# A change to a kernel

A Trainium2 kernel in Tile for eight cores. Each change is traced through the code before it is run; then its result is given, and at the end why.

## The inputs

From the reference program:

~~~python
D_MODEL = 1024
BATCH = 1
SEQ = 2048
DEPTH = 1
DN_HEADS = 4
DN_HEAD_DIM = 128
DN_WIDTH = DN_HEADS * DN_HEAD_DIM
DN_QKV_WIDTH = 3 * DN_WIDTH
DN_CONV = 4
DN_CHUNK = 64
SWA_HEADS = 8
SWA_KV_HEADS = 2
SWA_HEAD_DIM = 64
SWA_GROUP = SWA_HEADS // SWA_KV_HEADS
SWA_WIDTH = SWA_HEADS * SWA_HEAD_DIM
SWA_KV_WIDTH = SWA_KV_HEADS * SWA_HEAD_DIM
WINDOW = 128
SWA_BLOCK = 128
REL_BUCKETS = 32
REL_MAX_DIST = 128
N_BRANCHES = 2
D_FF = ((8 * D_MODEL // 3 + 255) // 256) * 256
D_IN = DN_QKV_WIDTH + DN_WIDTH + 2 * DN_HEADS + SWA_WIDTH + 2 * SWA_KV_WIDTH + N_BRANCHES * D_MODEL
EPS = 1e-6
kernel_name = "hybrid_gdn_swa_gated_merge"
_drawn_inputs = setup_float32
def setup_float32(seed: int = 0) -> dict:
    key = jax.random.key(0)
    ks = jax.random.split(key, 20)
    f32 = jnp.float32
    L = DEPTH
    def nrm(k, shape, scale):
        return jax.random.normal(k, shape, f32) * scale
    dt = jnp.exp(jax.random.uniform(ks[5], (L, DN_HEADS), f32, math.log(1e-3), math.log(1e-1)))
    return {
        "x": nrm(ks[0], (BATCH, SEQ, D_MODEL), 1.0),
        "attn_norm": 1.0 + nrm(ks[1], (L, D_MODEL), 0.02),
        "w_in": nrm(ks[2], (L, D_MODEL, D_IN), D_MODEL ** -0.5),
        "dn_conv": nrm(ks[3], (L, DN_CONV, DN_QKV_WIDTH), DN_CONV ** -0.5),
        "dn_a_log": jnp.log(jax.random.uniform(ks[4], (L, DN_HEADS), f32, 1.0, 16.0)),
        "dn_dt_bias": dt + jnp.log(-jnp.expm1(-dt)),
        "dn_out_norm": 1.0 + nrm(ks[6], (L, DN_HEAD_DIM), 0.02),
        "swa_q_norm": 1.0 + nrm(ks[7], (L, SWA_HEAD_DIM), 0.02),
        "swa_k_norm": 1.0 + nrm(ks[8], (L, SWA_HEAD_DIM), 0.02),
        "swa_sinks": nrm(ks[9], (L, SWA_HEADS), 0.5),
        "rel_bias": nrm(ks[10], (REL_BUCKETS, SWA_HEADS), 0.1),
        "w_branch_dn": nrm(ks[11], (L, DN_WIDTH, D_MODEL), DN_WIDTH ** -0.5),
        "w_branch_swa": nrm(ks[12], (L, SWA_WIDTH, D_MODEL), SWA_WIDTH ** -0.5),
        "w_out": nrm(ks[13], (L, D_MODEL, D_MODEL), D_MODEL ** -0.5),
        "ffn_norm": 1.0 + nrm(ks[14], (L, D_MODEL), 0.02),
        "w_gate": nrm(ks[15], (L, D_MODEL, D_FF), D_MODEL ** -0.5),
        "w_up": nrm(ks[16], (L, D_MODEL, D_FF), D_MODEL ** -0.5),
        "w_down": nrm(ks[17], (L, D_FF, D_MODEL), D_FF ** -0.5),
    }
def setup_float32(seed=0):
    import zlib
    import numpy as np
    out = dict(_drawn_inputs(seed))
    spreads = {}
    factors = {'attn_norm': 4.384,
     'dn_out_norm': 8.0,
     'swa_q_norm': 8.0,
     'swa_k_norm': 8.0,
     'swa_sinks': 200.0,
     'rel_bias': 24.277,
     'ffn_norm': 13.859}
    for name, (base, spread) in spreads.items():
        noise = np.random.default_rng([zlib.crc32(name.encode()), seed]).standard_normal(out[name].shape)
        drawn = base * np.exp(spread * noise) if base else spread * noise
        out[name] = __import__('jax').numpy.asarray(drawn.astype(out[name].dtype))
    for name, factor in factors.items():
        out[name] = (out[name] * factor).astype(out[name].dtype)
    return out
def setup_inputs():
    return {k: jnp.asarray(v).astype(jnp.bfloat16) for k, v in setup_float32(0).items()}
~~~

## The kernel

This version passes the check below. Parts that the changes do not touch are left out, as marked.

~~~python
import math
import numpy as np
import concourse.bass as bass
from concourse import mybir
F32 = mybir.dt.float32
BF = mybir.dt.bfloat16
I32 = mybir.dt.int32
AF = mybir.ActivationFunctionType
ALU = mybir.AluOpType
AX = mybir.AxisListType
NEG = -1.0e30
GROUPS = [list(range(8))]
NFT = 22
WB = 6
def input_shard_spec():
    return {}
def _bucket(dist):
    n = np.maximum(dist, 0)
    nf = np.maximum(n, 1).astype(np.float32)
    large = 16 + (np.log(nf / np.float32(16)) / np.float32(math.log(128 / 16)) * np.float32(16)).astype(np.int32)
    return np.where(n < 16, n, np.minimum(large, 31))
def _consts():
    i = np.arange(128)
    r, c = i[:, None], i[None, :]
    blk = lambda n: ((r // n) == (c // n)).astype(np.float32)
    ident = np.eye(128, dtype=np.float32)
    u_incl = (r <= c).astype(np.float32)
    m_incl = np.where(r <= c, 0.0, NEG).astype(np.float32)
    m_strict = np.where(r < c, 0.0, NEG).astype(np.float32)
    f32 = np.concatenate([ident, u_incl, m_incl, m_strict], axis=1)
    bm = np.concatenate([blk(16), blk(32) - blk(16), blk(64) - blk(32), blk(128) - blk(64), ident[::-1]], axis=1)
    one = np.zeros((32, 384), np.float32)
# ... lines 33 to 37 left out
    for k in range(8):
        per[k, k] = 1.0
        per[k, 8] = 1.0 if k > 0 else 0.0
        per[k, 9] = 0.0 if k > 0 else NEG
    return f32, bm, one, row, per
def kernel(tc, ins, outs):
    nc = tc.nc
    out = outs[0]
    V, A, P, T = nc.vector, nc.scalar, nc.gpsimd, nc.tensor
# ... lines 47 to 53 left out
    w_in = ins["w_in"]
    pid = nc.partition_id()
    from contextlib import ExitStack
    with ExitStack() as es:
        cst = es.enter_context(tc.sbuf_pool(name="cst", bufs=1))
        wp = es.enter_context(tc.sbuf_pool(name="wp", bufs=1))
        sb = es.enter_context(tc.sbuf_pool(name="sb", bufs=1))
        tmp = es.enter_context(tc.sbuf_pool(name="tmp", bufs=2))
        dram = es.enter_context(tc.tile_pool(name="dram", bufs=1, space=bass.MemoryType.DRAM))
# ... lines 63 to 65 left out
        def big(name, shape=None, dt=F32):
            return pbig.tile(shape or [128, 512], dt, name=name, tag="big")
        def dnp(name, shape=None, dt=F32):
            return pdn.tile(shape or [128, 512], dt, name=name, tag="dn")
        def attp(name, shape=None, dt=F32):
            return patt.tile(shape or [128, 512], dt, name=name, tag="att")
        xs = sb.tile([128, 3, 1024], BF, name="xs")
        start = (pid * 256 + 1920) % 2048
        nc.sync.dma_start(
            out=xs[:, 1:3, :], in_=x[0, bass.ds(pid * 256, 256), :].rearrange("(t p) d -> p t d", p=128)
        )
        nc.sync.dma_start(out=xs[:, 0, :], in_=x[0, bass.ds(start, 128), :])
        gB = cst.tile([128, 1024], BF, name="gB")
        P.dma_start(out=gB[:], in_=ins["attn_norm"][0:1, :].partition_broadcast(128))
        gB2 = cst.tile([128, 1024], BF, name="gB2")
        def wtile(src, c0, n, name):
            t = wp.tile([128, 8, n], BF, name=name, tag="w" if n > 8 else "wba", bufs=WB if n > 8 else 1)
            nc.sync.dma_start(out=t[:], in_=src[0, :, c0 : c0 + n].rearrange("(k p) c -> p k c", p=128))
            return t
        w_ba = wtile(w_in, 2048, 8, "w_ba")
        w_k = wtile(w_in, 512, 512, "w_k")
        w_v = wtile(w_in, 1024, 512, "w_v")
        w_q = wtile(w_in, 0, 512, "w_q")
        kf32 = cst.tile([128, 512], F32, name="kf32")
        P.dma_start(out=kf32[:], in_=t_f32[:, :])
# ... lines 91 to 94 left out
        per = cst.tile([128, 16], F32, name="per")
        P.dma_start(out=per[:], in_=t_per[bass.ds(pid, 1), :].partition_broadcast(128))
        ident = cst.tile([128, 128], BF, name="ident")
        V.tensor_copy(out=ident[:], in_=idf)
        small = cst.tile([64, 128], BF, name="small")
# ... lines 100 to 102 left out
        P.dma_start(out=small[48:49, :], in_=ins["dn_out_norm"][0:1, :])
# ... lines 104 to 106 left out
        hd = cst.tile([128, 16], BF, name="hd")
        P.dma_start(out=hd[:, 0:4], in_=ins["dn_a_log"][0:1, :].partition_broadcast(128))
        P.dma_start(out=hd[:, 4:8], in_=ins["dn_dt_bias"][0:1, :].partition_broadcast(128))
        P.dma_start(out=hd[:, 8:16], in_=ins["swa_sinks"][0:1, :].partition_broadcast(128))
        bm = cst.tile([128, 5, 128], BF, name="bm")
        P.dma_start(out=bm[:], in_=t_bm[:, :].rearrange("p (m c) -> p m c", m=5))
        P.dma_start(out=gB2[:], in_=ins["ffn_norm"][0:1, :].partition_broadcast(128))
        pst = dnp("pst", [128, 64], BF)
        T.transpose(pst[:, 0:51], small[0:51, :], ident[0:51, 0:51])
        colv = cst.tile([128, 64], F32, name="colv")
        V.tensor_copy(out=colv[:, 0:51], in_=pst[:, 0:51])
        hdf = cst.tile([128, 16], F32, name="hdf")
        V.tensor_copy(out=hdf[:], in_=hd[:])
        kg = cst.tile([128, 1], F32, name="kg")
        V.tensor_scalar(out=kg[:], in0=colv[:, 49:50], scalar1=colv[:, 50:51], scalar2=0.125, op0=ALU.mult, op1=ALU.mult)
        eps = cst.tile([128, 1], F32, name="eps")
        V.memset(eps[:], 1e-6)
        onec = cst.tile([128, 1], BF, name="onec")
        V.memset(onec[:], 1.0)
        def rsqrt(o, v, n, nm):
            yi = tmp.tile([128, n], I32, name=f"yi_{nm}", tag=f"yi{n}")
            V.tensor_scalar(
                out=yi[:], in0=v.bitcast(I32), scalar1=-0.5, scalar2=1597463007.0, op0=ALU.mult, op1=ALU.add
            )
            y = yi[:].bitcast(F32)
            for it in range(2):
                t = tmp.tile([128, n], F32, name=f"nt_{nm}{it}", tag=f"nt{n}")
                V.tensor_tensor(out=t[:], in0=y, in1=y, op=ALU.mult)
                V.scalar_tensor_tensor(out=t[:], in0=t[:], scalar=-0.5, in1=v, op0=ALU.mult, op1=ALU.mult)
                dst = o if it == 1 else y
                V.scalar_tensor_tensor(out=dst, in0=t[:], scalar=1.5, in1=y, op0=ALU.add, op1=ALU.mult)
        ss = sb.tile([128, 3], F32, name="ss")
        rstd = sb.tile([128, 3], F32, name="rstd")
        for t in range(3):
            junk = tmp.tile([128, 1024], BF, name=f"junk{t}", tag="xn", bufs=3)
            A.activation(out=junk[:], in_=xs[:, t, :], func=AF.Square, accum_out=ss[:, t : t + 1])
        V.tensor_scalar(out=ss[:], in0=ss[:], scalar1=1.0 / 1024, scalar2=1e-6, op0=ALU.mult, op1=ALU.add)
        rsqrt(rstd[:], ss[:], 3, "x")
        V.tensor_scalar(out=rstd[:, 0:1], in0=rstd[:, 0:1], scalar1=per[:, 8:9], scalar2=None, op0=ALU.mult)
        hT = sb.tile([128, 8, 384], BF, name="hT", tag="hT")
        for t in (1, 2, 0):
            xn = tmp.tile([128, 1024], BF, name=f"xn{t}", tag="xn", bufs=3)
            V.scalar_tensor_tensor(
                out=xn[:], in0=xs[:, t, :], scalar=rstd[:, t : t + 1], in1=gB[:], op0=ALU.mult, op1=ALU.mult
            )
            pt = big(f"pxt{t}", [128, 8, 128], BF)
            for k in range(8):
                T.transpose(pt[:, k, :], xn[:, k * 128 : k * 128 + 128], ident[:])
# ... lines 155 to 164 left out
        ab = sb.tile([128, 2, 8], F32, name="ab")
        V.tensor_scalar(out=ab[:, :, 0:4], in0=pba[:, :, 0:4], scalar1=-1.0, scalar2=None, op0=ALU.mult)
        for t in range(2):
            V.tensor_tensor(out=ab[:, t, 4:8], in0=pba[:, t, 4:8], in1=hdf[:, 4:8], op=ALU.add)
        sp = sb.tile([128, 2, 8], F32, name="sp")
        V.tensor_scalar(out=sp[:], in0=ab[:], scalar1=-1.0, scalar2=None, op0=ALU.mult)
        V.tensor_tensor(out=sp[:], in0=sp[:], in1=ab[:], op=ALU.min)
        A.activation(out=sp[:], in_=sp[:], func=AF.Exp)
        A.activation(out=sp[:], in_=sp[:], func=AF.Ln, bias=1.0)
        V.scalar_tensor_tensor(out=sp[:], in0=ab[:], scalar=0.0, in1=sp[:], op0=ALU.max, op1=ALU.add)
        nea = sb.tile([128, 4], F32, name="nea")
        A.activation(out=nea[:], in_=hdf[:, 0:4], func=AF.Exp)
        gneg = sb.tile([128, 2, 4], F32, name="gneg")
# ... lines 178 to 182 left out
        def conv_part(nm, w, base, order):
            dst = sb.tile([128, 4, 256], BF, name=f"{nm}T", tag="dD" if nm == "v" else f"{nm}T")
            raw[nm] = dst
            for h in order:
                ct = base + h
                ps = big(f"pc_{nm}{h}")
                for k in range(8):
                    T.matmul(
                        ps[:, 0:259], lhsT=w[:, k, h * 128 : h * 128 + 128], rhs=hT[:, k, 125:384], start=k == 0, stop=k == 7
                    )
                acc = tmp.tile([128, 256], F32, name=f"acc_{nm}{h}", tag="acc", bufs=4)
# ... lines 194 to 199 left out
                A.activation(out=dst[:, h, :], in_=acc[:], func=AF.Silu)
            return dst
        kT = conv_part("k", w_k, 4, range(4))
        vT = conv_part("v", w_v, 8, range(4))
        qT = conv_part("q", w_q, 0, range(4))
        sz = sb.tile([128, 2, 512], BF, name="sz")
        for t in range(2):
            ps = big(f"pz{t}")
            for k in range(8):
                T.matmul(ps[:], lhsT=hT[:, k, 128 + t * 128 : 256 + t * 128], rhs=w_z[:, k, :], start=k == 0, stop=k == 7)
            A.activation(out=sz[:, t, :], in_=ps[:], func=AF.Silu)
        ksq = tmp.tile([128, 4, 256], BF, name="ksq", tag="xn", bufs=3)
        V.tensor_tensor(out=ksq[:], in0=kT[:], in1=kT[:], op=ALU.mult)
        pss = dnp("pss", [128, 2, 4])
        for t in range(2):
            for h in range(4):
                T.matmul(
                    pss[:, t, h : h + 1], lhsT=ksq[:, h, t * 128 : t * 128 + 128], rhs=onec[:], start=True, stop=True
                )
        lnk = sb.tile([128, 2, 4], F32, name="lnk")
        A.activation(out=lnk[:], in_=pss[:], func=AF.Ln, bias=eps[:])
        V.tensor_scalar(out=lnk[:], in0=lnk[:], scalar1=-0.5, scalar2=None, op0=ALU.mult)
        lna = sb.tile([128, 2, 4], F32, name="lna")
        V.scalar_tensor_tensor(out=lna[:], in0=sp[:, :, 0:4], scalar=-0.5, in1=lnk[:], op0=ALU.mult, op1=ALU.add)
        sbeta = sb.tile([128, 2, 4], F32, name="sbeta")
        A.activation(out=sbeta[:], in_=sp[:, :, 0:4], func=AF.Exp, scale=-0.5)
        pgc = dnp("pgc", [128, 2, 4])
        T.matmul(pgc[:], lhsT=uinc, rhs=gneg[:], start=True, stop=True)
        gc = sb.tile([128, 2, 4], F32, name="gc")
        V.tensor_copy(out=gc[:], in_=pgc[:])
        s_kbe = sb.tile([128, 2, 4], F32, name="s_kbe")
        V.tensor_tensor(out=s_kbe[:], in0=lna[:], in1=gc[:], op=ALU.add)
        A.activation(out=s_kbe[:], in_=s_kbe[:], func=AF.Exp)
        e1s = sb.tile([128, 2, 4], F32, name="e1s")
        V.tensor_tensor(out=e1s[:], in0=lna[:], in1=gc[:], op=ALU.subtract)
        e2s = sb.tile([128, 2, 4], F32, name="e2s")
        V.tensor_tensor(out=e2s[:], in0=lnk[:], in1=gc[:], op=ALU.subtract)
        egc = sb.tile([128, 2, 4, 128], BF, name="egc")
        egl = sb.tile([128, 2, 4], F32, name="egl")
        s_kd = sb.tile([128, 2, 4], F32, name="s_kd")
        E1 = sb.tile([128, 2, 4, 128], BF, name="E1", tag="dA")
        E2 = sb.tile([128, 2, 4, 128], BF, name="E2")
        rhs = sb.tile([128, 2, 4, 256], BF, name="rhs")
        kd = sb.tile([128, 2, 4, 128], BF, name="kd")
        Bm = sb.tile([128, 2, 4, 128], BF, name="Bm", tag="dB")
        Am = sb.tile([128, 2, 4, 128], BF, name="Am", tag="dC")
        qkT = sb.tile([128, 2, 4, 128], BF, name="qkT")
        uw = sb.tile([128, 2, 4, 256], BF, name="uw")
        gB_l = sb.tile([128, 2, 4, 128], F32, name="gB_l", tag="L4", bufs=2)
        V.tensor_copy(out=gB_l[:], in_=gneg[:].unsqueeze(3).to_broadcast([128, 2, 4, 128]))
        aB_l = sb.tile([128, 2, 4, 128], F32, name="aB_l", tag="L4", bufs=2)
        V.tensor_copy(out=aB_l[:], in_=lna[:].unsqueeze(3).to_broadcast([128, 2, 4, 128]))
        bch = lambda ap, n: ap.unsqueeze(2).to_broadcast([128, 4, n])
        for t in range(2):
            ts = slice(t * 128, t * 128 + 128)
            pg = dnp(f"pg{t}", [128, 4, 128])
            for h in range(4):
                T.matmul(pg[:, h, :], lhsT=gB_l[:, t, h, :], rhs=uinc, start=True, stop=True)
            gcB = tmp.tile([128, 4, 128], F32, name=f"gcB{t}", tag="f2k", bufs=4)
            V.tensor_copy(out=gcB[:], in_=pg[:])
            A.activation(out=egc[:, t], in_=gcB[:], func=AF.Exp)
            A.activation(out=egl[:, t, :], in_=gcB[:, :, 127], func=AF.Exp)
            V.tensor_tensor(out=s_kd[:, t, :], in0=e2s[:, t, :], in1=gcB[:, :, 127], op=ALU.add)
            A.activation(out=s_kd[:, t, :], in_=s_kd[:, t, :], func=AF.Exp)
            pa = dnp(f"pa{t}", [128, 4, 128])
            for h in range(4):
                T.matmul(pa[:, h, :], lhsT=aB_l[:, t, h, :], rhs=idf, start=True, stop=True)
            x1 = tmp.tile([128, 4, 128], F32, name=f"x1{t}", tag="f2k", bufs=4)
            x2_ = tmp.tile([128, 4, 128], F32, name=f"x2{t}", tag="f2k", bufs=4)
            for h in range(4):
                V.scalar_tensor_tensor(
                    out=x1[:, h, :], in0=gcB[:, h, :], scalar=e1s[:, t, h : h + 1], in1=mstr, op0=ALU.add, op1=ALU.add
                )
                V.scalar_tensor_tensor(
                    out=x2_[:, h, :], in0=gcB[:, h, :], scalar=e2s[:, t, h : h + 1], in1=minc, op0=ALU.add, op1=ALU.add
                )
            V.tensor_tensor(out=x1[:], in0=x1[:], in1=pa[:], op=ALU.add)
            A.activation(out=E1[:, t], in_=x1[:], func=AF.Exp)
            A.activation(out=E2[:, t], in_=x2_[:], func=AF.Exp)
            pk = dnp(f"pk{t}", [128, 4, 128], BF)
            for h in range(4):
                T.transpose(pk[:, h, :], kT[:, h, ts], ident[:])
            V.tensor_tensor(out=rhs[:, t, :, 128:256], in0=pk[:], in1=bch(s_kbe[:, t, :], 128), op=ALU.mult)
            V.tensor_tensor(out=kd[:, t], in0=pk[:], in1=bch(s_kd[:, t, :], 128), op=ALU.mult)
            pv = dnp(f"pv{t}", [128, 4, 128], BF)
            for h in range(4):
                T.transpose(pv[:, h, :], vT[:, h, ts], ident[:])
            V.tensor_tensor(out=rhs[:, t, :, 0:128], in0=pv[:], in1=bch(sbeta[:, t, :], 128), op=ALU.mult)
            pgr = dnp(f"pgr{t}", [128, 4, 128])
            for h in range(4):
                T.matmul(pgr[:, h, :], lhsT=kT[:, h, ts], rhs=kT[:, h, ts], start=True, stop=True)
            V.tensor_tensor(out=Bm[:, t], in0=pgr[:], in1=E1[:, t], op=ALU.mult)
            pat = dnp(f"pat{t}", [128, 4, 128], BF)
            for h in range(4):
                T.transpose(pat[:, h, :], Bm[:, t, h, :], ident[:])
            A.activation(out=Am[:, t], in_=pat[:], func=AF.Copy)
        mk = lambda i: bm[:, i, :].unsqueeze(1).to_broadcast([128, 4, 128])
        idb = ident[:].unsqueeze(1).to_broadcast([128, 4, 128])
        def dt_(nm, t):
            return tmp.tile([128, 4, 128], BF, name=f"{nm}{t}", tag="inv", bufs=16)
        def mm4(ps, l, r):
            for h in range(4):
                T.matmul(ps[:, h, :], lhsT=l[:, h, :], rhs=r[:, h, :], start=True, stop=True)
        Yf = {}
        for t in range(2):
            Bp, Ap = dt_("B0", t), dt_("A0", t)
            V.tensor_tensor(out=Bp[:], in0=Bm[:, t], in1=mk(0), op=ALU.mult)
            P.tensor_tensor(out=Ap[:], in0=Am[:, t], in1=mk(0), op=ALU.mult)
            Y, X = dt_("Y0", t), dt_("X0", t)
            V.tensor_tensor(out=Y[:], in0=idb, in1=Bp[:], op=ALU.subtract)
            P.tensor_tensor(out=X[:], in0=idb, in1=Ap[:], op=ALU.subtract)
            for s in range(3):
                pB = dnp(f"pB{t}{s}", [128, 4, 128])
                mm4(pB, Ap, Bp)
                pA = dnp(f"pA{t}{s}", [128, 4, 128])
                mm4(pA, Bp, Ap)
                Bn, An = dt_(f"B{s + 1}", t), dt_(f"A{s + 1}", t)
                V.tensor_copy(out=Bn[:], in_=pB[:])
                A.activation(out=An[:], in_=pA[:], func=AF.Copy)
                pY = dnp(f"pY{t}{s}", [128, 4, 128])
                mm4(pY, An, Y)
                pX = dnp(f"pX{t}{s}", [128, 4, 128])
                mm4(pX, Bn, X)
                Yn, Xn = dt_(f"Y{s + 1}", t), dt_(f"X{s + 1}", t)
                V.tensor_tensor(out=Yn[:], in0=pY[:], in1=Y[:], op=ALU.add)
                V.tensor_tensor(out=Xn[:], in0=pX[:], in1=X[:], op=ALU.add)
                Y, X, Bp, Ap = Yn, Xn, Bn, An
            for s in range(1, 4):
# ... lines 328 to 331 left out
                Z = dt_("Z", t)
# ... lines 333 to 337 left out
                if s < 3:
# ... lines 339 to 341 left out
                    W = dt_("W", t)
# ... lines 343 to 347 left out
                    X = Xn
                Y = Yn
            Yf[t] = Y
            for hp in range(2):
# ... lines 352 to 355 left out
                V.tensor_tensor(
                    out=uw[:, t, hp * 2 : hp * 2 + 2, :], in0=pu[:],
                    in1=sbeta[:, t, hp * 2 : hp * 2 + 2].unsqueeze(2).to_broadcast([128, 2, 256]), op=ALU.mult,
                )
        MT = sb.tile([128, 2, 4, 128], BF, name="MT")
        M1 = sb.tile([128, 4, 128], BF, name="M1")
        N1 = sb.tile([128, 4, 128], BF, name="N1")
        snd = sb.tile([128, 2, 4, 128], BF, name="snd")
        for t in range(2):
            pm = dnp(f"pm{t}", [128, 4, 128])
            for h in range(4):
                T.matmul(pm[:, h, :], lhsT=uw[:, t, h, 128:256], rhs=kd[:, t, h, :], start=True, stop=True)
            for h in range(4):
                V.scalar_tensor_tensor(
# ... lines 370 to 372 left out
        for h in range(4):
            T.matmul(pm1[:, h, :], lhsT=kd[:, 0, h, :], rhs=uw[:, 0, h, 128:256], start=True, stop=True)
        for h in range(4):
            V.scalar_tensor_tensor(
# ... lines 377 to 379 left out
        for h in range(4):
            T.matmul(pn1[:, h, :], lhsT=kd[:, 0, h, :], rhs=uw[:, 0, h, 0:128], start=True, stop=True)
        A.activation(out=N1[:], in_=pn1[:], func=AF.Copy)
        pnt = dnp("pnt", [128, 4, 128])
        for h in range(4):
            T.matmul(pnt[:, h, :], lhsT=MT[:, 1, h, :], rhs=N1[:, h, :], start=True, stop=False)
            T.matmul(pnt[:, h, :], lhsT=kd[:, 1, h, :], rhs=uw[:, 1, h, 0:128], start=False, stop=True)
        A.activation(out=snd[:, 0], in_=pnt[:], func=AF.Copy)
        pmt = dnp("pmt", [128, 4, 128])
        for h in range(4):
            T.matmul(pmt[:, h, :], lhsT=M1[:, h, :], rhs=MT[:, 1, h, :], start=True, stop=True)
        V.tensor_copy(out=snd[:, 1], in_=pmt[:])
        every = sb.tile([128, 8, 1024], BF, name="every", tag="LA")
        with tc.collective(replica_groups=GROUPS, shared_outs=[every[:]], sems=1) as cc:
            (recv,) = cc.sems
            inc = cc.remote_dma_broadcast_einops(
                every[:], snd[:].rearrange("p a h c -> p (a h c)"), remote_sem=recv, repeat="R p f -> S p R f"
            )
            cc.wait_inc(recv, inc, acquire=[every[:]])
        ev = lambda r, a, h: every[:, r, a * 512 + h * 128 : a * 512 + h * 128 + 128]
        qsq = tmp.tile([128, 4, 256], BF, name="qsq", tag="xn", bufs=3)
        V.tensor_tensor(out=qsq[:], in0=qT[:], in1=qT[:], op=ALU.mult)
# ... lines 402 to 407 left out
        qss = sb.tile([128, 2, 4], F32, name="qss")
        rqs = sb.tile([128, 2, 4], F32, name="rqs")
        V.tensor_scalar(out=qss[:], in0=psq[:], scalar1=128.0, scalar2=128e-6, op0=ALU.mult, op1=ALU.add)
        rsqrt(rqs[:], qss[:], 8, "q") if False else None
        rq2 = sb.tile([128, 8], F32, name="rq2")
        rsqrt(rq2[:], qss[:].rearrange("p a b -> p (a b)"), 8, "q")
        QeT = sb.tile([128, 2, 4, 128], BF, name="QeT", tag="dA")
        for t in range(2):
            ts = slice(t * 128, t * 128 + 128)
            pq = dnp(f"pq{t}", [128, 4, 128])
            for h in range(4):
                T.matmul(pq[:, h, :], lhsT=kT[:, h, ts], rhs=qT[:, h, ts], start=True, stop=True)
            V.tensor_tensor(out=qkT[:, t], in0=pq[:], in1=E2[:, t], op=ALU.mult)
            qg = tmp.tile([128, 4, 128], BF, name=f"qg{t}", tag="t1k", bufs=8)
            P.tensor_tensor(out=qg[:], in0=qT[:, :, ts], in1=egc[:, t], op=ALU.mult)
            pe = dnp(f"pe{t}", [128, 4, 128])
            for h in range(4):
                T.matmul(pe[:, h, :], lhsT=uw[:, t, h, 128:256], rhs=qkT[:, t, h, :], start=True, stop=True)
            V.tensor_tensor(out=QeT[:, t], in0=qg[:], in1=pe[:], op=ALU.subtract)
        one = cst.tile([32, 384], BF, name="one")
        P.dma_start(out=one[:], in_=t_one[:, :])
        relb = cst.tile([32, 8], BF, name="relb")
        P.dma_start(out=relb[:], in_=ins["rel_bias"][:, :])
        rowm = cst.tile([8, 384], F32, name="rowm")
        P.dma_start(out=rowm[:], in_=t_row[:, :])
        pb = attp("pb", [8, 384])
        T.matmul(pb[:], lhsT=relb[:], rhs=one[:], start=True, stop=True)
        brow = cst.tile([8, 384], BF, name="brow")
        V.tensor_tensor(out=brow[:], in0=pb[:], in1=rowm[:], op=ALU.add)
        dbias = dram.tile([8, 384], BF, name="dbias")
        P.dma_start(out=dbias[:], in_=brow[:])
        biasA = sb.tile([128, 8, 256], BF, name="biasA", tag="b4", bufs=2)
        src = dbias[:]
        biasR = sb.tile([128, 8, 256], BF, name="biasR", tag="sqm")
        P.dma_start(out=biasR[:], in_=bass.AP(src.tensor, src.offset, [[1, 128], [384, 8], [1, 256]]))
        for c in range(4):
            pj = attp(f"pj{c}", [128, 2, 256])
            T.matmul(pj[:], lhsT=bm[:, 4, :], rhs=biasR[:, 2 * c : 2 * c + 2, :], start=True, stop=True)
            V.tensor_copy(out=biasA[:, 2 * c : 2 * c + 2, :], in_=pj[:])
        biasB = sb.tile([128, 8, 256], BF, name="biasB", tag="b4", bufs=2)
        V.tensor_scalar(out=biasB[:, :, 0:128], in0=biasA[:, :, 0:128], scalar1=per[:, 9:10], scalar2=None, op0=ALU.add)
        V.tensor_copy(out=biasB[:, :, 128:256], in_=biasA[:, :, 128:256])
        v_sb = sb.tile([128, 3, 128], BF, name="v_sb")
        kTz = sb.tile([128, 2, 2, 384], BF, name="kTz")
        P.memset(kTz[:], 0.0)
        sst = sb.tile([128, 22], F32, name="sst")
        srs = sb.tile([128, 22], F32, name="srs")
        sk_r = sb.tile([128, 3, 128], F32, name="sk_r")
        for t in (1, 2, 0):
            ps = big(f"pskv{t}")
            for k in range(8):
                T.matmul(ps[:, 0:256], lhsT=hT[:, k, t * 128 : t * 128 + 128], rhs=w_skv[:, k, :], start=k == 0, stop=k == 7)
            V.tensor_copy(out=v_sb[:, t, :], in_=ps[:, 128:256])
            A.activation(out=sk_r[:, t, :], in_=ps[:, 0:128], func=AF.Copy)
        sq_r = sb.tile([128, 2, 512], F32, name="sq_r", tag="sqm")
        for t in range(2):
            ps = big(f"psq{t}")
            for k in range(8):
                T.matmul(ps[:], lhsT=hT[:, k, 128 + t * 128 : 256 + t * 128], rhs=w_sq[:, k, :], start=k == 0, stop=k == 7)
            A.activation(out=sq_r[:, t, :], in_=ps[:], func=AF.Copy)
        for t in range(2):
            s2 = tmp.tile([128, 512], F32, name=f"s2q{t}", tag="f2k", bufs=4)
            P.tensor_tensor(out=s2[:], in0=sq_r[:, t, :], in1=sq_r[:, t, :], op=ALU.mult)
            V.tensor_reduce(
                out=sst[:, t * 8 : t * 8 + 8], in_=s2[:].rearrange("p (g d) -> p g d", d=64), axis=AX.X, op=ALU.add
            )
        s2k = tmp.tile([128, 384], F32, name="s2k", tag="f2k", bufs=4)
# ... lines 475 to 477 left out
        V.tensor_reduce(out=sst[:, 16:22], in_=s2k[:].rearrange("p (g d) -> p g d", d=64), axis=AX.X, op=ALU.add)
        V.tensor_scalar(out=sst[:], in0=sst[:], scalar1=1.0 / 64, scalar2=1e-6, op0=ALU.mult, op1=ALU.add)
        rsqrt(srs[:], sst[:], 22, "s")
        qTs = sb.tile([128, 4, 256], BF, name="qTs")
        for t in range(2):
            qn = tmp.tile([128, 8, 64], BF, name=f"qn{t}", tag="t1k", bufs=8)
# ... lines 484 to 491 left out
        for t in (1, 2, 0):
            kn = tmp.tile([128, 2, 2, 64], BF, name=f"kn{t}", tag="kn")
# ... lines 494 to 506 left out
        m8 = sb.tile([128, 2, 8], F32, name="m8")
        nm8 = sb.tile([128, 2, 8], F32, name="nm8")
        den = sb.tile([128, 2, 8], F32, name="den")
        yTs = sb.tile([128, 4, 256], BF, name="yTs")
        for n in range(2):
            po = attp(f"po{n}")
            bias = biasB if n == 0 else biasA
            for j in range(4):
                g = j // 2
# ... lines 516 to 520 left out
                pr = tmp.tile([128, 2, 256], BF, name=f"pr{n}{j}", tag="t1k", bufs=8)
                for hh in range(2):
                    h = 2 * j + hh
                    lg = tmp.tile([128, 256], F32, name=f"lg{n}{h}", tag="acc", bufs=4)
# ... lines 525 to 536 left out
                pT = tmp.tile([128, 2, 2, 128], BF, name=f"pT{n}{j}", tag="t1k", bufs=8)
                V.tensor_copy(out=pT[:], in_=pt[:])
                for hh in range(2):
                    h = 2 * j + hh
                    for s in range(2):
                        T.matmul(
                            po[:, h * 64 : h * 64 + 64], lhsT=pT[:, hh, s, :], rhs=v_sb[:, n + s, g * 64 : g * 64 + 64],
                            start=s == 0, stop=s == 1,
                        )
            es8 = tmp.tile([128, 8], F32, name=f"es{n}", tag="es8")
            V.tensor_tensor(out=es8[:], in0=hdf[:, 8:16], in1=nm8[:, n, :], op=ALU.add)
            A.activation(out=es8[:], in_=es8[:], func=AF.Exp)
            V.tensor_tensor(out=es8[:], in0=es8[:], in1=den[:, n, :], op=ALU.add)
            V.reciprocal(es8[:], es8[:])
            ys = tmp.tile([128, 8, 64], BF, name=f"ys{n}", tag="t1k", bufs=8)
            V.tensor_tensor(
                out=ys[:], in0=po[:].rearrange("p (g d) -> p g d", d=64),
                in1=es8[:].unsqueeze(2).to_broadcast([128, 8, 64]), op=ALU.mult,
            )
            pt = attp(f"pyt{n}", [128, 4, 128], BF)
            for j in range(4):
                T.transpose(pt[:, j, :], ys[:, 2 * j : 2 * j + 2, :].rearrange("p a d -> p (a d)"), ident[:])
            A.activation(out=yTs[:, :, n * 128 : n * 128 + 128], in_=pt[:], func=AF.Copy)
        def wgrp(src, rows, c0, n, name):
            kk = rows // 128
            t = wp.tile([128, kk, n], BF, name=name, tag="w", bufs=WB)
            nc.sync.dma_start(out=t[:], in_=src[:, c0 : c0 + n].rearrange("(k p) c -> p k c", p=128))
            return t
        tg0 = sb.tile([128, 8, 256], BF, name="tg0")
        tg1 = sb.tile([128, 8, 256], BF, name="tg1", tag="L4", bufs=2)
        tg = [tg0, tg1]
        wg1 = [wgrp(w_in[0], 1024, 3848 + 512 * i, 512, f"wg1_{i}") for i in range(2)]
        w_bs = wgrp(ins["w_branch_swa"][0], 512, 0, 1024, "w_bs")
        wg0 = [wgrp(w_in[0], 1024, 2824 + 512 * i, 512, f"wg0_{i}") for i in range(2)]
        w_bd = wgrp(ins["w_branch_dn"][0], 512, 0, 1024, "w_bd")
        w_o = [wgrp(ins["w_out"][0], 1024, 512 * i, 512, f"w_o{i}") for i in range(2)]
        ms = sb.tile([128, 8, 256], BF, name="ms", tag="sqm")
        for br in (1, 0):
            wg = wg1 if br else wg0
            for np_ in range(4):
                ps = big(f"pgt{br}{np_}", [128, 2, 256])
                for q in range(2):
                    nt = np_ * 2 + q
                    for k in range(8):
                        T.matmul(
                            ps[:, q, :], lhsT=wg[nt // 4][:, k, (nt % 4) * 128 : (nt % 4) * 128 + 128], rhs=hT[:, k, 128:384],
                            start=k == 0, stop=k == 7,
                        )
                A.activation(out=tg[br][:, np_ * 2 : np_ * 2 + 2, :], in_=ps[:], func=AF.Tanh, scale=0.5)
        for np_ in range(4):
            ps = big(f"pbs{np_}", [128, 2, 256])
            for q in range(2):
                nt = np_ * 2 + q
                for k in range(4):
                    T.matmul(
                        ps[:, q, :], lhsT=w_bs[:, k, nt * 128 : nt * 128 + 128], rhs=yTs[:, k, :], start=k == 0, stop=k == 3
                    )
            V.scalar_tensor_tensor(
                out=ms[:, np_ * 2 : np_ * 2 + 2, :], in0=tg1[:, np_ * 2 : np_ * 2 + 2, :], scalar=1.0, in1=ps[:],
                op0=ALU.add, op1=ALU.mult,
            )
        sel = sb.tile([128, 8, 128], BF, name="sel", tag="dD")
        for j in range(1, 8):
            P.tensor_scalar(out=sel[:, j, :], in0=ident[:], scalar1=per[:, j : j + 1], scalar2=None, op0=ALU.mult)
        Sin_p = patt.tile([128, 512], F32, name="Sin_p", tag="att")
        S = every[:, 0, 0:512]
        for j in range(1, 8):
# ... lines 604 to 609 left out
            Sn = tmp.tile([128, 512], BF, name=f"S{j}", tag="t1k", bufs=8)
            V.tensor_tensor(out=Sn[:], in0=pS[:].rearrange("p h c -> p (h c)"), in1=every[:, j, 0:512], op=ALU.add)
            S = Sn[:]
        St = sb.tile([128, 2, 4, 128], BF, name="St", tag="dB")
        V.tensor_copy(out=St[:, 0].rearrange("p h c -> p (h c)"), in_=Sin_p[:])
# ... lines 615 to 617 left out
        V.tensor_tensor(out=St[:, 1], in0=pS[:], in1=N1[:], op=ALU.add)
        oss = sb.tile([128, 2, 4], F32, name="oss")
        ofac = sb.tile([128, 8], F32, name="ofac")
        yTd = sb.tile([128, 4, 256], BF, name="yTd", tag="dC")
        pos = []
        for t in range(2):
            po = dnp(f"pod{t}", [128, 4, 128])
            for h in range(4):
                T.matmul(po[:, h, :], lhsT=qkT[:, t, h, :], rhs=uw[:, t, h, 0:128], start=True, stop=False)
                T.matmul(po[:, h, :], lhsT=QeT[:, t, h, :], rhs=St[:, t, h, :], start=False, stop=True)
            osb = tmp.tile([128, 4, 128], F32, name=f"osb{t}", tag="f2k", bufs=4)
            V.tensor_tensor(out=osb[:], in0=po[:], in1=bch(rq2[:, t * 4 : t * 4 + 4], 128), op=ALU.mult)
            osq = tmp.tile([128, 4, 128], F32, name=f"osq{t}", tag="f2k", bufs=4)
# ... lines 631 to 633 left out
        V.tensor_scalar(out=oss[:], in0=oss[:], scalar1=1.0 / 128, scalar2=1e-6, op0=ALU.mult, op1=ALU.add)
        rsqrt(ofac[:], oss[:].rearrange("p a b -> p (a b)"), 8, "o")
        for t in range(2):
            yd = tmp.tile([128, 4, 128], BF, name=f"yd{t}", tag="t1k", bufs=8)
            for h in range(4):
                V.scalar_tensor_tensor(
                    out=yd[:, h, :], in0=pos[t][:, h, :], scalar=ofac[:, t * 4 + h : t * 4 + h + 1],
                    in1=sz[:, t, h * 128 : h * 128 + 128], op0=ALU.mult, op1=ALU.mult,
                )
            pt = dnp(f"pyd{t}", [128, 4, 128], BF)
            for h in range(4):
                T.transpose(pt[:, h, :], yd[:, h, :], ident[:])
            V.tensor_scalar(
                out=yTd[:, :, t * 128 : t * 128 + 128], in0=pt[:], scalar1=colv[:, 48:49], scalar2=None, op0=ALU.mult
            )
        mT = sb.tile([128, 8, 256], BF, name="mT", tag="hT")
        for np_ in range(4):
            ps = big(f"pbd{np_}", [128, 2, 256])
            for q in range(2):
                nt = np_ * 2 + q
                for k in range(4):
                    T.matmul(
                        ps[:, q, :], lhsT=w_bd[:, k, nt * 128 : nt * 128 + 128], rhs=yTd[:, k, :], start=k == 0, stop=k == 3
                    )
            mt_ = tmp.tile([128, 2, 256], BF, name=f"mt{np_}", tag="t1k", bufs=8)
            V.scalar_tensor_tensor(
                out=mt_[:], in0=tg0[:, np_ * 2 : np_ * 2 + 2, :], scalar=1.0, in1=ps[:], op0=ALU.add, op1=ALU.mult
            )
            V.tensor_tensor(out=mT[:, np_ * 2 : np_ * 2 + 2, :], in0=mt_[:], in1=ms[:, np_ * 2 : np_ * 2 + 2, :], op=ALU.add)
        x2 = [sb.tile([128, 1024], F32, name=f"x2_{t}", tag="L4", bufs=2) for t in range(2)]
        ss2 = sb.tile([128, 2, 2], F32, name="ss2")
        r2 = sb.tile([128, 2], F32, name="r2")
        h2T = sb.tile([128, 8, 256], BF, name="h2T", tag="b4", bufs=2)
        for t in range(2):
            for nh in range(2):
                ps = big(f"pwo{t}{nh}")
                for k in range(8):
                    T.matmul(
                        ps[:], lhsT=mT[:, k, t * 128 : t * 128 + 128], rhs=w_o[nh][:, k, :], start=k == 0, stop=k == 7
                    )
                xv = x2[t][:, nh * 512 : nh * 512 + 512]
                V.scalar_tensor_tensor(
                    out=xv, in0=ps[:], scalar=0.5, in1=xs[:, 1 + t, nh * 512 : nh * 512 + 512], op0=ALU.mult, op1=ALU.add
                )
                junk = tmp.tile([128, 512], BF, name=f"jk{t}{nh}", tag="xn", bufs=3)
                A.activation(out=junk[:], in_=xv, func=AF.Square, accum_out=ss2[:, t, nh : nh + 1])
            s1 = tmp.tile([128, 1], F32, name=f"s1{t}", tag="s1")
            V.tensor_tensor(out=s1[:], in0=ss2[:, t, 0:1], in1=ss2[:, t, 1:2], op=ALU.add)
            V.tensor_scalar(out=s1[:], in0=s1[:], scalar1=1.0 / 1024, scalar2=1e-6, op0=ALU.mult, op1=ALU.add)
            rsqrt(r2[:, t : t + 1], s1[:], 1, f"h{t}")
            h2 = tmp.tile([128, 1024], BF, name=f"h2{t}", tag="xn", bufs=3)
            V.scalar_tensor_tensor(out=h2[:], in0=x2[t][:], scalar=r2[:, t : t + 1], in1=gB2[:], op0=ALU.mult, op1=ALU.mult)
            pt = big(f"ph2{t}", [128, 8, 128], BF)
            for k in range(8):
                T.transpose(pt[:, k, :], h2[:, k * 128 : k * 128 + 128], ident[:])
            V.tensor_copy(out=h2T[:, :, t * 128 : t * 128 + 128], in_=pt[:])
        aT = sb.tile([128, NFT, 256], BF, name="aT", tag="LA")
        for fp in range(NFT // 2):
            wgu = wp.tile([128, 2, 8, 256], BF, name=f"wgu{fp}", tag="w", bufs=WB)
            nc.sync.dma_start(
                out=wgu[:, 0], in_=ins["w_gate"][0, :, fp * 256 : fp * 256 + 256].rearrange("(k p) c -> p k c", p=128)
            )
            nc.sync.dma_start(
                out=wgu[:, 1], in_=ins["w_up"][0, :, fp * 256 : fp * 256 + 256].rearrange("(k p) c -> p k c", p=128)
            )
            for q in range(2):
                ft = fp * 2 + q
                ps = big(f"pf{ft}", [128, 2, 256])
                for gu in range(2):
                    for k in range(8):
                        T.matmul(
                            ps[:, gu, :], lhsT=wgu[:, gu, k, q * 128 : q * 128 + 128], rhs=h2T[:, k, :], start=k == 0, stop=k == 7
                        )
                sg = tmp.tile([128, 256], F32, name=f"sg{ft}", tag="acc", bufs=4)
                A.activation(out=sg[:], in_=ps[:, 0, :], func=AF.Silu)
                V.tensor_tensor(out=aT[:, ft, :], in0=sg[:], in1=ps[:, 1, :], op=ALU.mult)
        wd = []
        for c in range(6):
            n = 4 if c < 5 else 2
            w = wp.tile([128, 4, 1024], BF, name=f"wd{c}", tag="w", bufs=WB)
            nc.sync.dma_start(
                out=w[:, 0:n, :], in_=ins["w_down"][0, c * 512 : c * 512 + n * 128, :].rearrange("(k p) c -> p k c", p=128)
            )
            wd.append(w)
        for t in range(2):
            for nh in range(2):
                ps = big(f"pd{t}{nh}")
                for ft in range(NFT):
                    T.matmul(
                        ps[:], lhsT=aT[:, ft, t * 128 : t * 128 + 128], rhs=wd[ft // 4][:, ft % 4, nh * 512 : nh * 512 + 512],
                        start=ft == 0, stop=ft == NFT - 1,
                    )
                ob = tmp.tile([128, 512], BF, name=f"ob{t}{nh}", tag="t1k", bufs=8)
                V.tensor_tensor(out=ob[:], in0=ps[:], in1=x2[t][:, nh * 512 : nh * 512 + 512], op=ALU.add)
                rc = wp.tile([128, 8, 512], BF, name=f"rc{t}{nh}", tag="w", bufs=WB)
                with tc.collective(replica_groups=GROUPS, shared_outs=[rc[:]], sems=1) as cc:
                    (recv,) = cc.sems
                    inc = cc.remote_dma_broadcast_einops(rc[:], ob[:], remote_sem=recv, repeat="R p f -> S p R f")
                    cc.wait_inc(recv, inc, acquire=[rc[:]])
                nc.scalar.dma_start(
                    out=out[0].rearrange("(r t p) d -> p r t d", t=2, p=128)[:, :, t, nh * 512 : nh * 512 + 512], in_=rc[:]
                )
~~~

## The check

Each version is built for the chip and then run in the instruction-level simulator with its race detector on. The run must end, and the outputs must be finite and agree with the reference within bounds. A version can fail by a data race, a semaphore race, a deadlock, NaN or inf, wrong values, a read of memory that it has not written, or a refusal by the build. The simulator fills memory that was never written with NaN and refuses most reads of bytes that still belong to an earlier tile. Tile gives a tile its slot at its first write; tiles of one tag take their slots in the order in which the code first writes them, while other ready work may be reordered; a deadlock over slots is found when the kernel is built.

## Change 1, to the kernel above

~~~diff
--- before.py
+++ after.py
@@ -2,6 +2,7 @@
 import numpy as np
 import concourse.bass as bass
 from concourse import mybir
+from concourse.libnrt import PhysicalAddress, get_dma_mask_from_physical, logical_to_physical_core_id
 F32 = mybir.dt.float32
 BF = mybir.dt.bfloat16
 I32 = mybir.dt.int32
@@ -239,12 +240,13 @@
         s_kd = sb.tile([128, 2, 4], F32, name="s_kd")
         E1 = sb.tile([128, 2, 4, 128], BF, name="E1", tag="dA")
         E2 = sb.tile([128, 2, 4, 128], BF, name="E2")
-        rhs = sb.tile([128, 2, 4, 256], BF, name="rhs")
+        ruw = sb.tile([128, 2, 2, 4, 256], BF, name="ruw", tag="rc1")
+        rhs = ruw[:, 0]
+        uw = ruw[:, 1]
         kd = sb.tile([128, 2, 4, 128], BF, name="kd")
         Bm = sb.tile([128, 2, 4, 128], BF, name="Bm", tag="dB")
         Am = sb.tile([128, 2, 4, 128], BF, name="Am", tag="dC")
         qkT = sb.tile([128, 2, 4, 128], BF, name="qkT")
-        uw = sb.tile([128, 2, 4, 256], BF, name="uw")
         gB_l = sb.tile([128, 2, 4, 128], F32, name="gB_l", tag="L4", bufs=2)
         V.tensor_copy(out=gB_l[:], in_=gneg[:].unsqueeze(3).to_broadcast([128, 2, 4, 128]))
         aB_l = sb.tile([128, 2, 4, 128], F32, name="aB_l", tag="L4", bufs=2)
@@ -295,8 +297,11 @@
             A.activation(out=Am[:, t], in_=pat[:], func=AF.Copy)
         mk = lambda i: bm[:, i, :].unsqueeze(1).to_broadcast([128, 4, 128])
         idb = ident[:].unsqueeze(1).to_broadcast([128, 4, 128])
+        invb = sb.tile([128, 2, 8, 4, 128], BF, name="invb", tag="rc3")
+        icnt = [0, 0]
         def dt_(nm, t):
-            return tmp.tile([128, 4, 128], BF, name=f"{nm}{t}", tag="inv", bufs=16)
+            icnt[t] += 1
+            return invb[:, t, icnt[t] % 8]
         def mm4(ps, l, r):
             for h in range(4):
                 T.matmul(ps[:, h, :], lhsT=l[:, h, :], rhs=r[:, h, :], start=True, stop=True)
@@ -436,7 +441,8 @@
         V.tensor_tensor(out=brow[:], in0=pb[:], in1=rowm[:], op=ALU.add)
         dbias = dram.tile([8, 384], BF, name="dbias")
         P.dma_start(out=dbias[:], in_=brow[:])
-        biasA = sb.tile([128, 8, 256], BF, name="biasA", tag="b4", bufs=2)
+        bias2 = sb.tile([128, 2, 8, 256], BF, name="bias2", tag="rc2")
+        biasA = bias2[:, 0]
         src = dbias[:]
         biasR = sb.tile([128, 8, 256], BF, name="biasR", tag="sqm")
         P.dma_start(out=biasR[:], in_=bass.AP(src.tensor, src.offset, [[1, 128], [384, 8], [1, 256]]))
@@ -444,7 +450,7 @@
             pj = attp(f"pj{c}", [128, 2, 256])
             T.matmul(pj[:], lhsT=bm[:, 4, :], rhs=biasR[:, 2 * c : 2 * c + 2, :], start=True, stop=True)
             V.tensor_copy(out=biasA[:, 2 * c : 2 * c + 2, :], in_=pj[:])
-        biasB = sb.tile([128, 8, 256], BF, name="biasB", tag="b4", bufs=2)
+        biasB = bias2[:, 1]
         V.tensor_scalar(out=biasB[:, :, 0:128], in0=biasA[:, :, 0:128], scalar1=per[:, 9:10], scalar2=None, op0=ALU.add)
         V.tensor_copy(out=biasB[:, :, 128:256], in_=biasA[:, :, 128:256])
         v_sb = sb.tile([128, 3, 128], BF, name="v_sb")
@@ -562,9 +568,9 @@
             t = wp.tile([128, kk, n], BF, name=name, tag="w", bufs=WB)
             nc.sync.dma_start(out=t[:], in_=src[:, c0 : c0 + n].rearrange("(k p) c -> p k c", p=128))
             return t
-        tg0 = sb.tile([128, 8, 256], BF, name="tg0")
-        tg1 = sb.tile([128, 8, 256], BF, name="tg1", tag="L4", bufs=2)
-        tg = [tg0, tg1]
+        tgs = sb.tile([128, 2, 8, 256], BF, name="tgs", tag="rc0")
+        tg = [tgs[:, 0], tgs[:, 1]]
+        tg0, tg1 = tg
         wg1 = [wgrp(w_in[0], 1024, 3848 + 512 * i, 512, f"wg1_{i}") for i in range(2)]
         w_bs = wgrp(ins["w_branch_swa"][0], 512, 0, 1024, "w_bs")
         wg0 = [wgrp(w_in[0], 1024, 2824 + 512 * i, 512, f"wg0_{i}") for i in range(2)]
@@ -663,7 +669,7 @@
         x2 = [sb.tile([128, 1024], F32, name=f"x2_{t}", tag="L4", bufs=2) for t in range(2)]
         ss2 = sb.tile([128, 2, 2], F32, name="ss2")
         r2 = sb.tile([128, 2], F32, name="r2")
-        h2T = sb.tile([128, 8, 256], BF, name="h2T", tag="b4", bufs=2)
+        h2T = sb.tile([128, 8, 256], BF, name="h2T", tag="sqm")
         for t in range(2):
             for nh in range(2):
                 ps = big(f"pwo{t}{nh}")
@@ -707,6 +713,10 @@
                 sg = tmp.tile([128, 256], F32, name=f"sg{ft}", tag="acc", bufs=4)
                 A.activation(out=sg[:], in_=ps[:, 0, :], func=AF.Silu)
                 V.tensor_tensor(out=aT[:, ft, :], in0=sg[:], in1=ps[:, 1, :], op=ALU.mult)
+        rc0 = sb.tile([128, 7, 512], BF, name="rc0", tag="rc0")
+        rc1 = sb.tile([128, 7, 512], BF, name="rc1", tag="rc1")
+        rc2 = sb.tile([128, 7, 512], BF, name="rc2", tag="rc2")
+        rc3 = sb.tile([128, 7, 512], BF, name="rc3", tag="rc3")
         wd = []
         for c in range(6):
             n = 4 if c < 5 else 2
@@ -715,21 +725,34 @@
                 out=w[:, 0:n, :], in_=ins["w_down"][0, c * 512 : c * 512 + n * 128, :].rearrange("(k p) c -> p k c", p=128)
             )
             wd.append(w)
-        for t in range(2):
-            for nh in range(2):
-                ps = big(f"pd{t}{nh}")
+        rcs = [rc0, rc1, rc2, rc3]
+        orow = out[0].rearrange("(r t p) d -> p r t d", t=2, p=128)
+        groups = [(0, 0, 512, 0, 0), (0, 512, 512, 1, 0), (1, 0, 512, 2, 0), (1, 512, 256, 3, 0), (1, 768, 256, 3, 256)]
+        with tc.collective(replica_groups=GROUPS, shared_outs=[r[:] for r in rcs], sems=len(groups)) as cc:
+            for gi, (t, c0, n, ri, off) in enumerate(groups):
+                ps = big(f"pd{gi}")
                 for ft in range(NFT):
                     T.matmul(
-                        ps[:], lhsT=aT[:, ft, t * 128 : t * 128 + 128], rhs=wd[ft // 4][:, ft % 4, nh * 512 : nh * 512 + 512],
+                        ps[:, 0:n], lhsT=aT[:, ft, t * 128 : t * 128 + 128], rhs=wd[ft // 4][:, ft % 4, c0 : c0 + n],
                         start=ft == 0, stop=ft == NFT - 1,
                     )
-                ob = tmp.tile([128, 512], BF, name=f"ob{t}{nh}", tag="t1k", bufs=8)
-                V.tensor_tensor(out=ob[:], in0=ps[:], in1=x2[t][:, nh * 512 : nh * 512 + 512], op=ALU.add)
-                rc = wp.tile([128, 8, 512], BF, name=f"rc{t}{nh}", tag="w", bufs=WB)
-                with tc.collective(replica_groups=GROUPS, shared_outs=[rc[:]], sems=1) as cc:
-                    (recv,) = cc.sems
-                    inc = cc.remote_dma_broadcast_einops(rc[:], ob[:], remote_sem=recv, repeat="R p f -> S p R f")
-                    cc.wait_inc(recv, inc, acquire=[rc[:]])
-                nc.scalar.dma_start(
-                    out=out[0].rearrange("(r t p) d -> p r t d", t=2, p=128)[:, :, t, nh * 512 : nh * 512 + 512], in_=rc[:]
-                )
+                ob = tmp.tile([128, n], BF, name=f"ob{gi}", tag="t1k", bufs=8)
+                V.tensor_tensor(out=ob[:], in0=ps[:, 0:n], in1=x2[t][:, c0 : c0 + n], op=ALU.add)
+                rc = rcs[ri]
+                for arm in tc.SwitchCoreId([mybir.EngineType.Pool], n=512):
+                    rank = arm.logical % 8
+                    chip = arm.logical - rank
+                    phys = [logical_to_physical_core_id(chip + r, arm.node_id_4, trn_type="TRN2") for r in range(8)]
+                    if rank == 0:
+                        total = sum(get_dma_mask_from_physical(phys[r], phys[0]).bit_count() for r in range(1, 8))
+                        if gi == 0:
+                            cc.wait_entry_barrier(synchronizes=[r[:] for r in rcs])
+                        cc.wait_inc(cc.sems[gi], total, acquire=[rc[:, :, off : off + n]])
+                        P.dma_start(out=orow[:, 0, t, c0 : c0 + n], in_=ob[:])
+                        P.dma_start(out=orow[:, 1:8, t, c0 : c0 + n], in_=rc[:, :, off : off + n])
+                    else:
+                        cc.remote_dma(
+                            rc[:, rank - 1, off : off + n], ob[:], remote_sem=cc.sems[gi],
+                            pid=PhysicalAddress.from_phys(phys[0]).pnc, routing_id=arm.pa.rid,
+                            dma_engine_mask=get_dma_mask_from_physical(phys[rank], phys[0]),
+                        )
~~~

### Trace

1. The hunks, in order.
 - Imports: three names from `concourse.libnrt`.
 - `rhs` and `uw` become halves of `ruw`, tag `rc1`.
 - `dt_` hands out slices of `invb` (tag `rc3`), slot `icnt[t] % 8`, instead of tag `inv` with 16 buffers.
 - `biasA` and `biasB` become halves of `bias2`, tag `rc2`.
 - `tg0` and `tg1` become halves of `tgs`, tag `rc0`; `tg1` leaves `L4`.
 - `h2T` moves from `b4` to `sqm`.
 - `rc0` to `rc3`, each [128, 7, 512] bf16, take the second turn of those four tags.
 - The tail: one collective with five semaphores and five column groups. Ranks 1 to 7 send to rank 0, and rank 0 alone writes `out`.

2. `ruw`: 2·2·4·256·2 = 8192 bytes, the former 4096 + 4096. `rhs[:, t, :, 128:256]` and `uw[:, t, h, 128:256]` index a [128, 2, 4, 256] view, the old shape. Every use keeps dim 0 as the partitions. No byte is shared between the halves.

3. Does rotating eight slots overwrite a live value? For t=0 the counter starts at 1: B0=1, A0=2, Y0=3, X0=4. Trip s=0: B1=5, A1=6, Y1=7, X1=0. Trip s=1: B2=1 and A2=2 replace B0 and A0, whose last reads were `mm4(pB, Ap, Bp)` and `mm4(pA, Bp, Ap)` of trip 0. Y2=3 and X2=4 replace Y0 and X0, last read by trip 0's additions. Trip s=2: B3=5, A3=6, Y3=7, X3=0. Each value lives one trip, four allocations make a trip, and eight slots hold two trips.

4. The merge loop (`for s in range(1, 4)`) is partly left out, so its exact count is not visible. Y is at 7 and X at 0 on entry. `Z`, `W`, a new Y, a new X and perhaps two masked operands make about six. With six, old Y's slot comes round again at the next trip's `Xn`, which is written from PSUM after the products using old Y are formed. Each t has its own eight slots, so `Yf[0]` is untouched by t=1. The reuse is inside one tile, where Tile orders a write after earlier reads of the same region. The hidden lines leave a small doubt only.

5. `bias2`: 8192 bytes, as `b4` held. `biasR` in `sqm` is a separate tile. `bias = biasB if n == 0 else biasA` keeps shape [128, 8, 256]. `tgs`: `tg[br]` is a slice, and `tg0, tg1 = tg` supplies both later names before their reads in `ms` and `mt_`.

6. `sqm` is now first written by `biasR`, `sq_r`, `ms`, `h2T` in code order. `ms` is last read in the `mT` additions, which precede `h2T`'s copy from `pt`; those additions do not wait on `h2T`. `L4` holds `gB_l`, `aB_l`, `x2_0`, `x2_1` on two slots; the first two are last read in the `pg` and `pa` matmuls. No cycle over slots appears.

7. Space, as bytes per partition.
 - `wp`: 6·8192 + 128 = 49280.
 - `sb`: two 6144 tiles, fifteen of 2048, four tags at 8192 (`rc0`, `rc1`, `rc2`, `L4`), two at 16384 (`LA`, `rc3`), `M1`+`N1` 2048, `sqm` 4096, `v_sb`+`kTz`+`sk_r` 5376, small ones 1152: 121216.
 - `tmp`: 6144 + 4096 + 8192 + 8192 + 1024 and about 900 small: 28544.
 - `cst`: about 11552.
 - The sum is 210592. The Trainium skill's SBUF page gives about 208 KiB usable, 212992. Some 2400 bytes remain, so the printed tiles fit; growth over the passing code is 4096. Tiles on unseen lines could use the margin, but those lines mostly show shared tags.

8. Receive tiles: 7·512·2 = 7168 fits each slot. Their former tenants end early: `tgs` at `mt_`, `ruw` at the `po` products, `bias2` in attention, `invb` at `pu`. Can a sender write rank 0's slot while it is still in use there? `shared_outs` lists all four tiles, so rank 0's ready signal covers them, and `cc.wait_entry_barrier(synchronizes=...)` ties the barrier to them. How `remote_dma` waits for that signal lies inside the builder; it is the same collective object that handled `remote_dma_broadcast_einops`.

9. Groups: (0, 0–511), (0, 512–1023), (1, 0–511), (1, 512–767), (1, 768–1023). All columns of both t are covered once. Slots: `rc0`, `rc1`, `rc2`, `rc3[0:256]`, `rc3[256:512]`; groups 3 and 4 are disjoint columns. `ps[:, 0:n]` stays in one bank, with start and stop around 22 products.

10. Semaphores: each group has its own `cc.sems[gi]`, so no later send can satisfy an earlier wait. Senders r=1..7 use `get_dma_mask_from_physical(phys[r], phys[0])`, and rank 0 waits for the sum of those masks' bits. The Trainium skill's DMA page says each participating engine posts one increment, behind its own data, and that only the full count means landed; a total over all seven senders is that full count. Masks on the two sides are the same function of the same arguments.

11. Sender `rank` writes `rc[:, rank - 1, off:off+n]`, indices 0 to 6. Rank 0 stores `orow[:, 1:8]` from them, and `orow[:, 0]` from its own `ob`. Middle trip: rank 4, group 2, writes `rc2[:, 3, 0:512]`, stored at r=4, t=1. Rows match `pid * 256`. The store follows `wait_inc` on the same Pool sequencer, and the skill says a semaphore wait for a DMA happens on the issuing sequencer before dispatch. Closed for order.

12. `ob` uses `t1k` with eight buffers; five are written, so none is reused by another group. The old `w`-tag receive tiles go, together with their four collectives and waits; `wd` still takes six slots of six.

13. Ranks 1 to 7 no longer write `out`. Each core in the passing code wrote the whole of it, so core 0's copy alone is complete here. Which cores' copies the check compares is not printed; the deliberate rank-0 gather suggests core 0. This is the largest open point besides the barrier.

14. Weighing: slots, shapes, counts and columns close. The riskiest new access is the remote write into `rc[:, rank - 1, ...]`, closed by `shared_outs` on one side and `cc.wait_inc(cc.sems[gi], total, ...)` on the other. Should it fail, unwritten outputs of other cores or an entry-barrier mismatch come first. The forecast is a pass.

Verdict before the run: it passes the check (chance of passing: 66 in 100).

### Result

The version passed the check.

## Why change 1 passed

A near version read memory that it had not written, or went out of bounds:

~~~text
concourse.bass_interp.WorkerFailure: Worker process crashed during simulation: 5 (exit code 1), 8 (exit code 1)
Worker 5 raised RuntimeError: Attempt to read data for sbuf tensor rc0_2348 (id: 252) accessed memory that's potentially conflicting with
- tgs_1390 (line 571, id: 164)
(The other workers' errors are in this exception's `raised`, and on stderr.)
~~~

From that version to this one:

~~~diff
--- before.py
+++ after.py
@@ -749,4 +749,6 @@
                             cc.wait_entry_barrier(synchronizes=[r[:] for r in rcs])
                         cc.wait_inc(cc.sems[gi], total, acquire=[rc[:, :, off : off + n]])
+                        P.dma_start(out=orow[:, 0, t, c0 : c0 + n], in_=ob[:])
+                        P.dma_start(out=orow[:, 1:8, t, c0 : c0 + n], in_=rc[:, :, off : off + n])
                     else:
                         cc.remote_dma(
@@ -755,5 +757,2 @@
                             dma_engine_mask=get_dma_mask_from_physical(phys[rank], phys[0]),
                         )
-                eng = nc.sync if gi % 2 else nc.scalar
-                eng.dma_start(out=orow[:, 0, t, c0 : c0 + n], in_=ob[:])
-                eng.dma_start(out=orow[:, 1:8, t, c0 : c0 + n], in_=rc[:, :, off : off + n])
~~~

Only rank 0's `rc0` to `rc3` ever receive data: every sender passes `pid=PhysicalAddress.from_phys(phys[0]).pnc`. On ranks 1 to 7 those bytes still belong to the earlier tenants of tags `rc0` to `rc3`. The change is therefore easiest to break at the store of `rc[:, :, off : off + n]`, which must run on rank 0 alone. Here it stands inside `if rank == 0:`, after `cc.wait_inc(cc.sems[gi], total, acquire=[rc[:, :, off : off + n]])`.

The near version kept both stores after the arms, on `nc.sync` or `nc.scalar`, so every core ran them. Its message fits: worker 5 read `rc0`, and the simulator found the bytes potentially conflicting with `tgs`, the first holder of that tag. That worker is likely a sender. The deciding rule is the checker's refusal to read bytes of an earlier tile, confirmed by the message.

On rank 0 the order rests on `acquire=`. `wait_inc` holds no engine; it declares a count, and this core's later accesses to the acquired slice wait for it. The store reads exactly that slice, and each group has its own semaphore. `shared_outs` covers the earlier tenants. The pass does not prove how the chip would behave.

The trace in hindsight. The forecast was right. Steps 10 and 11 decided it: separate counts, and the store of `orow[:, 1:8]` from rank 0's own slots.

Step 11 is false in "The store follows `wait_inc` on the same Pool sequencer": by default `wait_inc` executes nothing and holds no engine. The store waits because it reads the slice named in `acquire=`.

Step 13 saw that only rank 0 writes `out`, but no step asked what a sender would read from its own `rc`, which is the real risk.

The result settles step 13's doubt about the other cores' `out` and step 8's about the barrier, for this check. Step 4 rested on left-out lines and guessed "about six". Step 7's sums recount: 121216, 210592, margin 2400, growth 4096.

To carry over. When a broadcast becomes a gather to one rank, check that every read of the receive tile stands inside that rank's arm and is covered by `acquire=`, since the other ranks' slots still hold the tag's earlier tile.
